# A change to a kernel

A Trainium2 kernel in Tile. Each change is traced through the code before it is run; then its result is given, and at the end why.

## The inputs

From the reference program:

~~~python
D_MODEL = 1024
BATCH = 1
SEQ = 128
DEPTH = 2
DEC_BATCH = 1
DEC_SEQ = 1024
PAST_LEN = 128
GRID_W = 64
N_HEADS = 8
N_KV_HEADS = 2
HEAD_DIM = 64
ATTN_WIDTH = N_HEADS * HEAD_DIM
KV_WIDTH = N_KV_HEADS * HEAD_DIM
CONV_WIDTH = D_MODEL // 4
CONV_GROUPS = 4
CONV_KSIZE = 31
HYENA_WIDTH = D_MODEL // 4
HYENA_ORDER = 2
HYENA_SHORT = 3
HYENA_POS_BANDS = 16
HYENA_POS_DIM = 1 + 2 * HYENA_POS_BANDS
HYENA_FILTER_HIDDEN = 64
HYENA_MIN_DECAY = math.log(1e-2) / 1.5
HYENA_MAX_DECAY = math.log(1e-2) / 0.3
MIX_WIDTH = ATTN_WIDTH + CONV_WIDTH + HYENA_WIDTH
IN_WIDTH = ATTN_WIDTH + 2 * KV_WIDTH + 2 * CONV_WIDTH + (HYENA_ORDER + 1) * HYENA_WIDTH
IN_SPLITS = (ATTN_WIDTH, ATTN_WIDTH + KV_WIDTH, ATTN_WIDTH + 2 * KV_WIDTH,
             ATTN_WIDTH + 2 * KV_WIDTH + 2 * CONV_WIDTH)
FFN_DIM = 2816
FFN_KSIZE = 3
ROPE_BASE = 10000.0
NORM_EPS = 1e-6
Q_BLOCK = 128
kernel_name = "hybrid_conv_gqa_hyena_prefix_dit_step"
~~~

The reference program's inputs, by name, type and shape:

~~~text
x_prompt: float32 [1, 128, 1024]
x_sample: float32 [1, 1024, 1024]
cache_k: float32 [1, 2, 128, 2, 64]
cache_v: float32 [1, 2, 128, 2, 64]
c: float32 [1, 1024]
c_ctx: float32 [1024]
norm1: float32 [2, 1024]
norm2: float32 [2, 1024]
w_mod: float32 [2, 1024, 6144]
b_mod: float32 [2, 6144]
w_in: float32 [2, 1024, 2048]
q_norm: float32 [2, 64]
k_norm: float32 [2, 64]
conv_dw_w: float32 [2, 31, 256]
conv_dw_b: float32 [2, 256]
conv_gn_w: float32 [2, 256]
conv_gn_b: float32 [2, 256]
conv_pw_w: float32 [2, 256, 256]
conv_pw_b: float32 [2, 256]
hy_short_w: float32 [2, 3, 768]
hy_short_b: float32 [2, 768]
hy_f_w1: float32 [2, 33, 64]
hy_f_b1: float32 [2, 64]
hy_f_w2: float32 [2, 64, 64]
hy_f_b2: float32 [2, 64]
hy_f_w3: float32 [2, 64, 1024]
hy_f_b3: float32 [2, 1024]
hy_freq: float32 [2, 64]
hy_bias: float32 [2, 2, 256]
w_o: float32 [2, 1024, 1024]
ffn_w_up: float32 [2, 1024, 5632]
ffn_dw_w: float32 [2, 3, 5632]
ffn_dw_b: float32 [2, 5632]
ffn_w_down: float32 [2, 2816, 1024]
final_norm: float32 [1024]
~~~

## The kernel

This version passes the check below. Parts that the changes do not touch are left out, as marked.

~~~python
import math
from contextlib import ExitStack
import numpy as np
import concourse.bass as bass
import concourse.tile as tile
from concourse import mybir
F32 = mybir.dt.float32
F32R = mybir.dt.float32r
AF = mybir.ActivationFunctionType
ALU = mybir.AluOpType
AX = mybir.AxisListType
DM = 1024
NP = 128
L = 1024
NT = NP + L
DEPTH = 2
EPS = 1e-6
SQH = math.sqrt(0.5)
SEG = [(0, 384), (384, 768), (768, 1152)]
PARTS = {0: [(0, 0, 128), (1, 128, 384)], 1: [(1, 384, 768)], 2: [(1, 768, 1152)]}
V_N1, V_N2, V_BMOD, V_QN, V_KN, V_CW, V_CB, V_GW, V_GB, V_PB = 0, 8, 16, 64, 65, 66, 128, 130, 132, 134
V_SW, V_SB, V_FW, V_FB, V_FN, NV = 136, 154, 160, 292, 336, 344
RESIDUES = [0, 4, 2, 6, 1, 5, 3, 7]
PAIRS = [(0, 4), (2, 6), (1, 3), (5, 7)]
MIX = [6, 7, 4, 5, 0, 1, 2, 3]
def _split(a):
    a = np.asarray(a, np.float64)
    m, e = np.frexp(a)
    hi = np.ldexp(np.round(m * 4096.0) / 4096.0, e)
    lo = a - hi
    m, e = np.frexp(lo)
    lo = np.ldexp(np.round(m * 4096.0) / 4096.0, e)
    return hi.astype(np.float32), lo.astype(np.float32)
def _constants():
# ... lines 35 to 43 left out
    def pack(mats, pairs):
        out = []
        for pr in pairs:
            h = [_split(m) for r in pr for m in mats[r]]
            out.append(np.concatenate([x[0] for x in h] + [x[1] for x in h], axis=1))
        return np.stack(out)
    c["dftf"] = pack(fwd, [(q, q + 4) for q in range(4)])
    c["dfti"] = pack(inv, PAIRS)
    o = []
    for r in range(8):
        h = [_split(m) for m in flt[r]]
        o.append(np.concatenate([x[0] for x in h] + [x[1] for x in h], axis=1))
    c["dfte"] = np.stack(o)
    th = math.pi * ((2 * k + 1) * p % 512) / 256.0
    h = [_split(m) for m in (np.cos(th), -np.sin(th))]
    hi_ = [_split(m) for m in (np.cos(th).T / NP, -np.sin(th).T / NP)]
    c["dftp"] = np.stack([np.concatenate([x[0] for x in y] + [x[1] for x in y], axis=1) for y in (h, hi_)])
    z, win = [], []
    delta = np.abs(np.linspace(math.log(1e-2) / 1.5, math.log(1e-2) / 0.3, 256, dtype=np.float32))
    for n in (NP, L):
        t = np.linspace(0.0, 1.0, n, dtype=np.float32)[:, None]
        w = np.float32(2.0 * math.pi) * np.arange(n, dtype=np.float32)[:, None] / np.float32(n)
        b = np.linspace(1e-4, 15, 16, dtype=np.float32)[None, :]
        z.append(np.concatenate([t, np.cos(b * w), np.sin(-b * w)], axis=-1).T)
        win.append(np.exp(-t * delta[None, :]))
    c["ztab"] = np.concatenate(z, axis=1).astype(np.float32)
    ws = win[1].reshape(128, 8, 256)
    c["win"] = np.concatenate([ws, win[0][:, None, :]], axis=1).astype(np.float32).reshape(128, 9 * 256)
    inv_f = np.float32(10000.0) ** (-np.arange(0, 32, 2, dtype=np.float32) / np.float32(32))
    t = np.arange(L)
# ... lines 74 to 93 left out
SEGF = [(0, 386, 0, 386), (386, 770, 386, 770), (770, 1154, 770, 1152)]
P2_TAPS, TAPS_PRIO = 6, 300
SIDE_TAPS = 10
OUT_PRIO = 100
ORDER = [([10, 11, 12, 13, 14, 15, 0, 4, 5, 1, 8, 6, 9, 7, 2, 3], 9), ([10, 11, 12, 13, 14, 15, 0, 4, 5, 1, 8, 6, 9, 7, 2, 3], 9)]
MX_LAG = 1
def MX_NOW(j, half):
    return j == 0 and half == 0
class Kern:
    def __init__(self, ctx, tc, ins, outs, dbg=None):
        self.tc, self.nc, self.i, self.o = tc, tc.nc, ins, outs
        self.dbg = dbg or {}
        self.one = ctx.enter_context(tc.tile_pool(name="one", bufs=1))
        self.wp = ctx.enter_context(tc.tile_pool(name="wp", bufs=2))
        self.sm = ctx.enter_context(tc.tile_pool(name="sm", bufs=2))
        self.dp = ctx.enter_context(tc.tile_pool(name="dp", bufs=1, space=bass.MemoryType.DRAM))
        self.pa = ctx.enter_context(tc.tile_pool(name="pa", bufs=1, space=bass.MemoryType.PSUM))
        self.n = 0
        self.kept = {}
        self.wl_eng = tc.nc.gpsimd
        self.norm_pool = (2, 5)
    def uid(self):
        self.n += 1
        return self.n
    def ring(self, ctx, name, m, t, side=None):
        r = {}
        if m:
            r["m"] = self.pool(ctx, name + "m", m, side)
        r["t"] = self.psum(ctx, name + "t", t, side)
        return r
    def psum(self, ctx, name, bufs, side=None):
        return ctx.enter_context(self.tc.tile_pool(name=name, bufs=bufs, space=bass.MemoryType.PSUM, side=side, reuse_waits="tile"))
    def use(self, r):
        self.r = r
    def stream(self, gen, r):
        while True:
            old, self.r = self.r, r
            try:
                x = next(gen, Kern)
            finally:
                self.r = old
            if x is Kern:
                return
            yield x
    def pool(self, ctx, name, bufs, side=None):
        return ctx.enter_context(self.tc.tile_pool(name=name, bufs=bufs, side=side, reuse_waits="tile"))
    def M(self, name, dt=F32):
        return self.r["m"].tile([128, 512], dt, tag="m", name=name)
    def T(self, name):
        return self.r["t"].tile([128, 512], F32, tag="t", name=name)
    def N(self, name, tag, bufs, dt=F32):
        return (self.rp if tag == "rp" else self.np).tile([128, 384], dt, tag=tag, name=name, bufs=bufs)
    def A(self, name):
        return self.pa.tile([128, 512], F32, tag="t", name=name)
    def small(self, shape, name, dt=F32, bufs=2):
        return self.sm.tile(shape, dt, tag=name, name=name, bufs=bufs)
    def dram(self, shape, name):
        return self.dp.tile(shape, F32, name=name, tag=name)
    def dump(self, name, ap, off=None):
        if name in self.dbg:
            d = self.dbg[name]
            self.nc.sync.dma_start(d if off is None else off(d), ap)
    def act(self, out, in_, f=AF.Identity, **k):
        return self.nc.scalar.activation(out, in_, f, **k)
    def tt(self, out, a, b, op, eng=None):
        return (eng or self.nc.vector).tensor_tensor(out, a, b, op=op)
    def add(self, out, a, b, eng=None):
        return self.tt(out, a, b, ALU.add, eng)
    def sub(self, out, a, b, eng=None):
        return self.tt(out, a, b, ALU.subtract, eng)
    def mul(self, out, a, b, eng=None):
        return self.tt(out, a, b, ALU.mult, eng)
    def stt(self, out, a, s, b, op0, op1, eng=None):
        return (eng or self.nc.vector).scalar_tensor_tensor(out, a, s, b, op0=op0, op1=op1)
    def soon(self):
        return self.tc.high_priority(offset=OUT_PRIO)
    def hilo(self, hi, lo, src, hi_eng="act", lo_eng=None):
        if hi_eng == "act":
            self.nc.scalar.copy(hi, src)
        else:
            hi_eng.tensor_copy(hi, src)
        self.tt(lo, src, hi.bitcast(F32), ALU.subtract, lo_eng)
    def mm(self, out, l, r, start, stop):
        self.nc.tensor.matmul(out, l, r, start=start, stop=stop)
    def mm3(self, out, lh, ll, rh, rl, start, stop):
        self.mm(out, lh, rh, start, False)
        self.mm(out, lh, rl, False, False)
        self.mm(out, ll, rh, False, stop)
    def tr(self, out, in_):
        n = in_.shape[0]
        self.nc.tensor.transpose(out, in_, self.ident[:n, :n])
    def const(self, out, name, k):
        if (name, k) in self.kept:
            self.nc.sync.dma_start(out.bitcast(F32), self.kept[name, k][:])
        else:
            self.nc.gpsimd.dma_start(out, self.i[name][k])
            d = self.kept[name, k] = self.dram(list(out.shape), f"{name}{k}r")
            self.nc.sync.dma_start(d[:], out.bitcast(F32))
    def wload(self, src):
        nc = self.nc
        raw = self.wp.tile([128, 512], F32, tag="wr", name="wraw", bufs=2)
        wh = self.wp.tile([128, 512], F32R, tag="wh", name="whi", bufs=4)
        wl = self.wp.tile([128, 512], F32R, tag="wl", name="wlo", bufs=4)
        nc.sync.dma_start(raw[:], src)
        self.hilo(wh[:], wl[:], raw[:], lo_eng=self.wl_eng)
        return wh, wl
    def wqueue(self, srcs, ahead=2, prio=0):
        q, got, pos = list(srcs), [], [0]
        def get(more=ahead):
            k = pos[0]
            pos[0] += 1
            while len(got) < min(len(q), k + 1 + more):
                with self.tc.high_priority(offset=prio):
                    got.append(self.wload(q[len(got)]))
            w, got[k] = got[k], None
            return w
        return get
    def dense(self, w, xh, xl, name, by_seg=False, order=range(8), segs=SEG, tick=None):
        ts = [self.T(name) for _ in segs]
        def part(h, wh, wl, t, a, b):
            for k in range(4):
                n = 4 * h + k
                c = order[n]
                self.mm3(t[:, : b - a], wh[:, 128 * k : 128 * k + 128], wl[:, 128 * k : 128 * k + 128],
                         xh[c][:, a:b], xl[c][:, a:b], n == 0, n == 7)
# ... lines 219 to 231 left out
    def setup(self):
        nc, i = self.nc, self.i
        cst = self.one.tile([128, 262], F32, name="cst")
# ... lines 235 to 237 left out
        self.eps = self.one.tile([128, 3], F32, name="eps")
        nc.vector.memset(self.eps[:, 0:1], EPS)
        nc.vector.memset(self.eps[:, 1:2], 64 * EPS)
        nc.vector.memset(self.eps[:, 2:3], 1.0)
        self.ones = self.eps[:, 2:3].to_broadcast([128, 64])
        cd = self.one.tile([128, 16], F32, name="cd")
        nc.sync.dma_start(cd[:], i["cond"])
        self.vec = []
        for l in range(DEPTH):
            v = self.one.tile([128, NV], F32, name=f"vec{l}")
            nc.sync.dma_start(v[:], i["vec"][l])
            self.vec.append(v)
        self.modT = [self.one.tile([128, 2, 48], F32, name=f"mod{l}") for l in range(DEPTH)]
        self.aff = [self.one.tile([128, 2, 2, 8], F32, name=f"aff{l}") for l in range(DEPTH)]
        self.cwh = [self.one.tile([128, 62], F32, name=f"cwh{l}") for l in range(DEPTH)]
        self.cws = [self.one.tile([128, 30], F32, name=f"cws{l}") for l in range(DEPTH)]
        self.gnh = [self.one.tile([128, 4], F32, name=f"gnh{l}") for l in range(DEPTH)]
        for l in range(DEPTH):
            nc.vector.tensor_scalar(self.cwh[l][:], self.vec[l][:, V_CW : V_CW + 62], 0.5, None, op0=ALU.mult)
            h = self.cwh[l][:].rearrange("p (c k) -> p c k", c=2)
            self.add(self.cws[l][:].rearrange("p (c k) -> p c k", c=2), h[:, :, 0:30:2], h[:, :, 1:31:2])
            nc.vector.tensor_scalar(self.gnh[l][:], self.vec[l][:, V_GW : V_GW + 4], 0.5, None, op0=ALU.mult)
        self.cpad = self.one.tile([128, 8, 32], F32, name="cpad")
        nc.gpsimd.memset(self.cpad[:], 0.0)
        self.act(self.cpad[:, :, 0:2], cd[:].rearrange("p (a b) -> p a b", a=8), AF.Silu)
        self.hidD = self.dram([128, NT], "hidD")
        self.khD = [self.dram([2, 4, 128, 1024], f"khD{l}") for l in range(DEPTH)]
# ... lines 265 to 273 left out
        self.kpD = self.dram([128, 128], "kpD")
# ... lines 275 to 277 left out
    def mod(self, l, b, wm, n):
        nc, m = self.nc, None
        for k0 in range(0, 8, n):
            ws = []
            for k in range(k0, k0 + n):
                w = wm.tile([128, 2048], F32, tag="wm", name="wmod")
# ... lines 284 to 290 left out
            if m is None:
                m = wm.tile([128, 512], F32, tag="modm", name="modm", bufs=1)
# ... lines 293 to 304 left out
        for which, bank, off, nv in ((0, 0, 8, V_N1), (1, 2, 32, V_N2)):
# ... lines 306 to 310 left out
    def rms_acc(self, acc, c, x, seg, eng=None):
        a, b = seg
        self.rms_add(acc[:, a:b], x[:, a:b], c == 0, eng)
    def rms_add(self, acc, x, first, eng):
        if first:
            self.act(acc, x, AF.Square)
        else:
            m = self.M("sq")[:, : x.shape[-1]]
            self.act(m, x, AF.Square)
            self.add(acc, acc, m, eng)
    def rms_of(self, acc, seg):
        nc = self.nc
        a, b = seg
        t = self.A("rms")
        for j in range(3):
            self.mm(t[:, 2 * j : 2 * j + 2], acc[:, a + 128 * j : a + 128 * j + 128], self.inv1k, True, True)
        sd = self.small([128, 3], "sd")
        self.act(sd[:], t[:, 0:6].rearrange("p (a b) -> p a b", b=2)[:, :, 0], AF.Sqrt, bias=self.eps[:, 0:1])
        rr = self.small([128, 3], "rr")
        nc.vector.reciprocal(rr[:], sd[:])
        return rr
    def rms_rows(self, rr):
        R = self.A("rmsb")
        for j in range(3):
            self.mm(R[:, 128 * j : 128 * j + 128], rr[:, j : j + 1].to_broadcast([128, 128]), self.ident, True, True)
        m = self.N("rms", "nsq", 3)
        self.nc.scalar.copy(m[:], R[:, :384])
        return m
    def norm_seg(self, l, which, x, rr, hh, hl, s):
        nc, sh, g = self.nc, 0 if which == 0 else 24, self.nc.gpsimd
        a, b = SEG[s]
        R = self.rms_rows(rr)
        for c in range(8):
            y, xc = self.N("nt", "nw", 4), x(c, a, b)
            hi, lo = hh[c][:, a:b], hl[c][:, a:b]
            AB = [(u - a, v - a, self.aff[l][:, which, cond, c : c + 1], self.modT[l][:, cond, sh + c : sh + c + 1]) for cond, u, v in PARTS[s]]
# ... lines 347 to 358 left out
        def part(h, n, t, s):
            a, b = SEG[s]
            for k in range(4):
                for n_, t_ in zip(n, t):
                    wh, wl = ws[n_][h]
                    self.mm3(t_[:, : b - a], wh[:, 128 * k : 128 * k + 128], wl[:, 128 * k : 128 * k + 128],
                             hh[4 * h + k][:, a:b], hl[4 * h + k][:, a:b], h + k == 0, h == 1 and k == 3)
        def norm(s, rr):
            self.norm_seg(l, which, x, rr, hh, hl, s)
# ... lines 368 to 391 left out
    def sums64(self, xs, t=None, n0=0):
        t = self.A("s64") if t is None else t
        n = n0
        for x in xs:
            for j in range(0, x.shape[-1], 128):
                self.mm(t[:, 2 * n : 2 * n + 2], x[:, j : j + 128], self.sel, True, True)
                n += 1
        return t[:, : 2 * n].rearrange("p (n e) -> p n e", e=2)
    def bcast64(self, r, n0, n1, name):
        R = self.A(name)
        for j in range(n0, n1):
            for u in range(2):
                self.mm(R[64 * u : 64 * u + 64, 128 * (j - n0) : 128 * (j - n0) + 128],
                        r[:, j, u : u + 1].to_broadcast([128, 64]), self.ident, True, True)
        return R
    def sin(self, y, n):
        nc = self.nc
        MAG = 12582912.0
# ... lines 410 to 419 left out
    def filter_mlp(self, fp):
        nc, i = self.nc, self.i
        z, n = fp.tile([128, NT], F32, tag="z", name="z"), fp.tile([128, 384], F32, tag="sn", name="sn")
        y = [fp.tile([128, NT], F32, tag="y0", name="y0"), z]
        hw = fp.tile([128, 259], F32, tag="hw", name="hw")
# ... lines 425 to 438 left out
    def filt_taps(self, l, o, r):
# ... lines 440 to 442 left out
        else:
            w = f.p.tile([128, 256], F32, tag="win", name="win", bufs=2)[:]
# ... lines 445 to 456 left out
        x = f.p.tile([128, 1024], F32R, tag="fe", name="eos", bufs=2)
        self.hilo(x[:, 0:512], x[:, 512:1024], eo[:])
        return x
    def filt_mat(self, p, r, bufs, keep=True):
        t = p.tile([128, 768], F32R, tag="fm", name="fmt", bufs=bufs)
        if keep:
            self.const(t[:], "dfte", r)
        else:
            self.nc.gpsimd.dma_start(t[:], self.i["dfte"][r])
        return t
    def filt(self, l, fp, eng=None, mats=None):
        nc = self.nc
        class f:
            p = fp
            hid = fp.tile([65, NT], F32, tag="fhid", name="fhid", bufs=1)
# ... lines 472 to 479 left out
        for o in range(2):
            f.w3[o] = fp.tile([65, 512], F32, tag="fw3", name="fw3", bufs=1)
# ... lines 482 to 485 left out
            f.hb[o] = fp.tile([1, 256], F32, tag="fhb", name="fhb", bufs=1)
# ... lines 487 to 490 left out
    def filt_one(self, l, o, eng):
        nc, f = self.nc, self.f
        xs = {}
        def two(name):
            t = f.p.tile([128, 1024], F32, tag="fb", name=name, bufs=7)
            return t[:, 0:512], t[:, 512:1024]
        def comp(r, c):
            x, mt = xs[r]
            t = self.T("fc")
            for half in range(2):
                m = c + half
                self.mm3(t[:, 256 * half : 256 * half + 256], mt[:, 128 * m : 128 * m + 128], mt[:, 384 + 128 * m : 512 + 128 * m],
                         x[:, 256 * half : 256 * half + 256], x[:, 512 + 256 * half : 768 + 256 * half], True, True)
            return t
        def load(r):
            xs[r] = (self.filt_taps(l, o, r), f.mats[r] if o == 0 and f.mats else self.filt_mat(f.p, r, 3 - l))
        def ahead(r):
            n = RESIDUES.index(r) + 1
            if n < 8:
                load(RESIDUES[n])
# ... lines 511 to 548 left out
        A, B = self.M("fA")[:], self.M("fB")[:]
        C, D = d1i, d3r
# ... lines 551 to 557 left out
        def v(x):
            return x.rearrange("p (c x) -> p c x", c=2)
        for n, (E, X, sc) in enumerate(((E0, O0, 1.0), (E2, O2, 1.0))):
            t = f.p.tile([128, 1024], F32, tag="fb", name="fK", bufs=7)
# ... lines 562 to 566 left out
        for n, sc in ((2, SQH), (3, -SQH)):
            t = f.p.tile([128, 1024], F32, tag="fb", name="fK", bufs=7)
# ... lines 569 to 574 left out
    def filt_prompt(self, l, o, eng=None):
        nc, f = self.nc, self.f
        x = self.filt_taps(l, o, 8)
        F = f.p.tile([128, 768], F32R, tag="fm", name="fmt", bufs=3 - l)
# ... lines 579 to 588 left out
    def H(self, name, dt=F32):
        return self.hy.tile([128, 1024], dt, tag="h", name=name)
    def short(self, l, m, ts):
        nc, v = self.nc, self.vec[l]
        raw = self.hs.tile([128, 1156], F32, tag="raw", name="raw", bufs=1)
# ... lines 594 to 601 left out
        z = self.hs.tile([128, 1156], F32, tag="zs", name="zs", bufs=3)
# ... lines 603 to 608 left out
    def to_tokens(self, zz, ra, rb):
        t = self.T("tok")
        for u, r in enumerate((ra, rb)):
            for c in range(2):
                self.tr(t[:, 256 * u + 128 * c : 256 * u + 128 * c + 128], zz[c][:, 129 + r : 1153 : 8])
        return t
    def to_tokens_p(self, zz):
        t = self.T("tokp")
        for c in range(2):
            self.tr(t[:, 128 * c : 128 * c + 128], zz[c][:, 0:128])
        return t
    def hy_v(self, zz):
        self.u = {}
        for q in (0, 2, 1, 3):
            t = self.to_tokens(zz, q, q + 4)
            x = self.H("u", F32R)
            self.hilo(x[:, 0:512], x[:, 512:1024], t[:])
            for n, r in enumerate((q, q + 4)):
                self.u[r] = (x[:, 256 * n : 256 * n + 256], x[:, 512 + 256 * n : 768 + 256 * n])
        t = self.to_tokens_p(zz)
        self.up = self.hq.tile([128, 512], F32R, tag="up", name="up", bufs=1)
        self.hilo(self.up[:, 0:256], self.up[:, 256:512], t[:, 0:256])
    def hy_g1(self, zz):
        nc = self.nc
        t = self.to_tokens_p(zz)
        g = self.M("g1")
        nc.scalar.copy(g[:, :256], t[:, :256])
        nc.sync.dma_start(self.g1D[4, :, :256], g[:, :256])
        for n, (ra, rb) in enumerate(PAIRS):
            t = self.to_tokens(zz, ra, rb)
            g = self.M("g1")
            nc.scalar.copy(g[:], t[:])
            nc.sync.dma_start(self.g1D[n], g[:])
            yield
    def load_g1(self, n):
        g = self.hq.tile([128, 512], F32, tag="g1", name="g1l", bufs=1)
        w = 512 if n < 4 else 256
        self.nc.sync.dma_start(g[:, :w], self.g1D[n, :, :w])
        return g[:, :w]
    def hy_prompt(self, l, o):
        nc = self.nc
        FG = self.hq.tile([128, 1024], F32R, tag="fm", name="pmat", bufs=2)
        for n in range(2):
            self.const(FG[:, 512 * n : 512 * n + 512], "dftp", n)
        F, G = FG[:, 0:512], FG[:, 512:1024]
        X = self.T("xp")
# ... lines 655 to 657 left out
        K = self.hq.tile([128, 1024], F32, tag="kh", name="khatp", bufs=2)
# ... lines 659 to 661 left out
        def v(x):
            return x.rearrange("p (c x) -> p c x", c=2)
        K = v(K[:, :512])
# ... lines 665 to 676 left out
    def hy_conv(self, l, o, mid):
        nc = self.nc
        def v2(x):
            return x.rearrange("p (c x) -> p c x", c=2)
        def sw(x):
            return v2(x)[:, ::-1, :]
        def v4(t):
            return t[:].rearrange("p (n x) -> p n x", n=4)
        def two(name):
            t = self.H(name)
            return t[:, 0:512], t[:, 512:1024]
        def part(F, n, r):
            t = self.T("ft")
            uh, ul = self.u[r]
            for c in range(2):
                j = 128 * (2 * n + c)
                self.mm3(t[:, 256 * c : 256 * c + 256], F[:, j : j + 128], F[:, 512 + j : 640 + j], uh, ul, True, True)
            return t
        def sd(q):
            F = self.hq.tile([128, 1024], F32R, tag="fm", name="fmat", bufs=2)
            self.const(F[:], "dftf", q)
            a = part(F, 0, q)
            m = self.M("ta")
            nc.scalar.copy(m[:], a[:])
            b = part(F, 1, q + 4)
            s, d = two("sd")
            self.add(s, m[:], b[:])
            self.sub(d, m[:], b[:])
            return s, d
# ... lines 706 to 722 left out
        A, C, B, D = (t[:, 256 * k : 256 * k + 256] for k in range(4))
# ... lines 724 to 727 left out
        J, K_ = two("jk")
# ... lines 729 to 733 left out
        Y = []
        for n in range(4):
            X = self.H("X")
# ... lines 737 to 747 left out
            K = self.hq.tile([128, 1024], F32, tag="kh", name="khat", bufs=2)
            nc.sync.dma_start(K[:], self.khD[l][o, n])
            def kb(c):
                return K[:, 512 * c : 512 * c + 512].unsqueeze(1).to_broadcast([128, 2, 512])
# ... lines 752 to 777 left out
        V, W = two("vw")
# ... lines 779 to 793 left out
        for n in range(4):
            Z = self.H("Z")
# ... lines 796 to 808 left out
            F = self.hq.tile([128, 1024], F32R, tag="fm", name="imat", bufs=2)
# ... lines 810 to 817 left out
    def hyena(self, l, za, zb):
# ... lines 819 to 821 left out
        def mid0():
            t = self.hy_prompt(l, 0)
            m = self.M("u2p")
            self.mul(m[:, 0:256], t[:, 0:256], self.load_g1(4))
            self.up = self.hq.tile([128, 512], F32R, tag="up", name="up", bufs=1)
            self.hilo(self.up[:, 0:256], self.up[:, 256:512], m[:, 0:256])
# ... lines 828 to 841 left out
        def mid1():
            for c in range(2):
                g = self.hs.tile([128, 1156], F32, tag="zs", name="g2", bufs=3)
                nc.sync.dma_start(g[:, :1153], self.g2D[c])
                g2.append(g)
                out.append(self.hs.tile([128, NT], F32, tag="zs" if c else "raw", name="hyo", bufs=3 if c else 1))
# ... lines 848 to 870 left out
    def mix_out(self, l, c, x, a, b):
        nc = self.nc
        for p in range(0, b - a, 512):
            n = min(512, b - a - p)
            h, lo = self.M("mh", F32R), self.M("ml", F32R)
            self.hilo(h[:, :n], lo[:, :n], x[:, p : p + n])
            nc.sync.dma_start(self.mixD[l][0, c, :, a + p : a + p + n], h[:, :n].bitcast(F32))
            nc.sync.dma_start(self.mixD[l][1, c, :, a + p : a + p + n], lo[:, :n].bitcast(F32))
        self.dump(f"mix{l}", x, lambda d: d[:, c, a:b])
# ... lines 880 to 892 left out
    def normed(self, l, ts, w, scale, eps, done, dst):
# ... lines 894 to 910 left out
        for s in range(3):
            R = self.bcast64(sd, 3 * s, 3 * s + 3, "nr")
# ... lines 913 to 918 left out
    def do_q(self, l, j, ts):
        return self.normed(l, ts, self.vec[l][:, V_QN : V_QN + 1], 1.0, self.eps[:, 1:2],
                           lambda x: self.nc.sync.dma_start(self.qpD[j], x), lambda p, a, b: self.qD[j, p, :, a:b])
    def do_k(self, l, ts):
        nc = self.nc
        def done(x):
            nc.sync.dma_start(self.kpD[:], x)
            nc.sync.dma_start(self.o["nk"][l], x)
        yield from self.normed(l, ts, self.vec[l][:, V_KN : V_KN + 1], 1.0 / 64, self.eps[:, 0:1], done, lambda p, a, b: self.kD[p, :, a:b])
        m, hi, lo = self.N("ck", "rp", 4), self.N("ckh", "rp", 4, F32R), self.N("ckl", "rp", 4, F32R)
        nc.sync.dma_start(m[:, :128], self.i["ckT"][l])
        self.hilo(hi[:, :128], lo[:, :128], m[:, :128])
        nc.sync.dma_start(self.kD[0, :, L:NT], hi[:, :128].bitcast(F32))
        nc.sync.dma_start(self.kD[1, :, L:NT], lo[:, :128].bitcast(F32))
    def do_v(self, l, ts):
        nc = self.nc
        ms = []
        for s in range(3):
            with self.soon():
                m = self.N("vraw", "nw", 4)
                nc.scalar.copy(m[:], ts[s][:, :384])
# ... lines 940 to 957 left out
    def do_gate(self, ts):
        ms = []
        for t in ts:
            with self.soon():
                m = self.N("th", "nw", 4)
                self.act(m[:], t[:, :384], AF.Tanh, scale=0.5)
            ms.append(m)
        return ms
    def do_glu(self, l, c, th, ta):
        for s, (a, b) in enumerate(SEG):
            with self.soon():
                self.stt(th[s][:], th[s][:], 1.0, ta[s][:, :384], ALU.add, ALU.mult)
            self.nc.sync.dma_start(self.uD[c, :, a:b], th[s][:])
    def open_short(self):
        self.hctx = ExitStack()
        self.hs = self.pool(self.hctx, f"hs{self.uid()}", 1, "right")
    def phase1(self, l, x, pre):
        nc = self.nc
        with ExitStack() as ctx:
            with self.tc.high_priority(offset=P4_PRIO[0] + 40):
                self.np = self.pool(ctx, f"np{l}", 1)
                hp = self.pool(ctx, f"h{l}", 8)
                hh = [hp.tile([128, NT], F32R, tag="hh", name="hh") for _ in range(8)]
                hl = [hp.tile([128, NT], F32R, tag="hl", name="hl") for _ in range(8)]
            self.wl_eng = nc.vector
            self.rp = self.pool(ctx, f"rp{l}", 1)
            main = self.ring(ctx, f"p{l}", 2, 4)
# ... lines 985 to 990 left out
            def tick(n):
                next(post, None)
                if n % 3 < 2 and bg is not None:
                    next(bg, None)
            for k, m in enumerate(order):
# ... lines 996 to 1001 left out
                if m == 11:
# ... lines 1003 to 1007 left out
                    self.cs = cp.tile([128, 2 * L], F32, tag="cs", name="cs")
# ... lines 1009 to 1050 left out
    def open_attention(self, l):
        nc = self.nc
        self.actx = ctx = ExitStack()
        self.sp = self.psum(ctx, f"S{l}", 1, "right")
        kp = self.pool(ctx, f"kv{l}", 1, "right")
        self.K1, self.K2 = [], []
        for g in range(2):
            r = slice(64 * g, 64 * g + 64)
            t = kp.tile([128, NT], F32R, tag=f"ka{g}", name="k1")
            nc.gpsimd.dma_start(t[0:64, :].bitcast(F32), self.kD[0, r, :])
            nc.gpsimd.dma_start(t[64:128, :].bitcast(F32), self.kD[1, r, :])
            self.K1.append(t)
            t = kp.tile([66, NT], F32R, tag=f"kb{g}", name="k2")
            nc.gpsimd.memset(t[64:66, :].bitcast(F32), 1.0)
            nc.gpsimd.dma_start(t[0:64, :].bitcast(F32), self.kD[0, r, :])
            self.K2.append(t)
        self.qp = kp
        self.cp = self.pool(ctx, f"cv{l}", 1, "right")
    def phase2(self, l, mods):
        nc = self.nc
        with ExitStack() as ctx:
            tp = self.pool(ctx, f"tp{l}", 1)
            self.ap = self.pool(ctx, f"at{l}", 1)
            kp = self.pool(ctx, f"v{l}", 1)
            main = {"m": self.pool(ctx, f"g{l}", 5), "t": self.pa}
            side = {"m": self.pool(ctx, f"gc{l}", 3), "t": self.pa}
# ... lines 1077 to 1079 left out
            V = self.V = kp.tile([128, 18, 64], F32, tag="v", name="vt")
            nc.sync.dma_start(V[:, 0:16, :], self.vD[:].rearrange("p a b e -> p (a b) e"))
            nc.sync.dma_start(V[:, 16:18, :], self.i["cv"][l].rearrange("p (b e) -> p b e", b=2))
            bgs = [self.stream(self.prompt_attention(l, kp), side), self.stream(self.tapped_conv(l, tp, self.cp), side)]
            if mods is not None:
                bgs.append(self.stream(mods(wm), side))
# ... lines 1086 to 1090 left out
    def prompt_attention(self, l, kp):
        nc = self.nc
        KP = []
        for g in range(2):
            t = kp.tile([128, 128], F32, tag=f"kp{g}", name="kpt")
            for u in range(2):
                nc.sync.dma_start(t[64 * u : 64 * u + 64, :], self.kpD[64 * g : 64 * g + 64, :])
            KP.append(t)
        VP = kp.tile([128, 128], F32, tag="vp", name="vpt")
        nc.sync.dma_start(VP[:], self.vpD[:])
        for j in range(4):
            g = j // 2
            qp, P = self.M("qp"), self.M("pp")
            nc.sync.dma_start(qp[:, :128], self.qpD[j])
            rs = self.small([128, 2], "prs")
            for hd in range(2):
                r = slice(64 * hd, 64 * hd + 64)
                t = self.T("sp")
                self.mm(t[:, :128], qp[r, :128], KP[g][r, :], True, True)
                nb = self.small([128, 1], "pnb")
                nc.vector.tensor_reduce(nb[:], t[:, :128], op=ALU.max, axis=AX.X)
                nc.vector.tensor_scalar(nb[:], nb[:], -1.0, None, op0=ALU.mult)
                self.act(P[:, 128 * hd : 128 * hd + 128], t[:, :128], AF.Exp, bias=nb[:], accum_out=rs[:, hd : hd + 1])
            nc.vector.reciprocal(rs[:], rs[:])
            yield
            for hd in range(2):
                p = P[:, 128 * hd : 128 * hd + 128]
                nc.vector.tensor_scalar(p, p, rs[:, hd : hd + 1], None, op0=ALU.mult)
            t = self.T("ppt")
            for hd in range(2):
                self.tr(t[:, 128 * hd : 128 * hd + 128], P[:, 128 * hd : 128 * hd + 128])
            m = self.M("ppm")
            nc.scalar.copy(m[:, :256], t[:, :256])
            t = self.T("avp")
            for hd in range(2):
                self.mm(t[64 * hd : 64 * hd + 64, :128], VP[:, 64 * g : 64 * g + 64], m[:, 128 * hd : 128 * hd + 128], True, True)
            if self.dbg:
                x = self.M("dbg")
# ... lines 1129 to 1132 left out
    def maxes(self, j):
        nc, g, Q = self.nc, j // 2, []
        for u in range(2):
            r = slice(64 * u, 64 * u + 64)
            a = self.qp.tile([128, L], F32R, tag="q1", name="q1", bufs=4)
            b = self.qp.tile([66, L], F32R, tag="q2", name="q2", bufs=4)
# ... lines 1139 to 1144 left out
        def put(b, half, n):
            t = self.sp.tile([128, 512], F32, tag="S", name="mxt", bufs=3)
            for k in range(4):
                self.tr(t[0:2, 128 * k : 128 * k + 128], n[:, k, :].bitcast(F32))
            nc.scalar.copy(b[64:66, 512 * half : 512 * half + 512], t[0:2, :])
        for half in range(2):
            for a, b in Q:
                m3 = self.small([128, 4, 3], "mx3")
                for k in range(4):
                    i = 512 * half + 128 * k
                    for s in range(3):
                        S = self.sp.tile([128, 512], F32, tag="S", name="S", bufs=3)
                        self.mm(S[:, :384], a[:, i : i + 128], self.K1[g][:, 384 * s : 384 * s + 384], True, True)
                        nc.vector.tensor_reduce(m3[:, k, s : s + 1], S[:, :384], op=ALU.max, axis=AX.X)
                    if k == MX_LAG and tail:
                        put(*tail)
                        tail = None
                    if k == 3:
                        mx, n = self.small([128, 4], "mx"), self.small([128, 4, 2], "nmx", F32R)
                        nc.vector.tensor_reduce(mx[:], m3[:], op=ALU.max, axis=AX.X)
                        nc.vector.tensor_scalar(n[:, :, 0], mx[:], -1.0, None, op0=ALU.mult)
                        self.stt(n[:, :, 1], mx[:], -1.0, n[:, :, 0].bitcast(F32), ALU.mult, ALU.subtract)
                        tail = b, half, n
                        if MX_NOW(j, half):
                            put(*tail)
# ... lines 1170 to 1174 left out
    def attention(self, l, bgs):
        nc, ap, K1, K2, V = self.nc, self.ap, self.K1, self.K2, self.V
        pend, acc, fins, part, held = [], {}, [], [], {}
        def gather(j, half, c, P):
            k = c % 2
            if c < 2:
                held[k] = P
            elif j == 3 and half == 1 and c == 8:
                part.append(P)
            else:
                if c < 4:
                    part.append(ap.tile([128, 1024], F32, tag=f"e{k}", name="es", bufs=1))
                self.add(part[k][:], held[k][:] if c < 4 else part[k][:], P[:], None if k else nc.gpsimd)
        def drain(n):
            while len(pend) > n:
                j, half, c, P = pend.pop(0)
                g = j // 2
                if c == 0:
                    acc[0] = [self.sq.tile([128, 512], F32, tag=f"av{u}", name=n) for u, n in enumerate(("av", "avs"))]
                o, sm = acc[0]
                for u in range(2):
                    self.mm(o[64 * u : 64 * u + 64, :], V[:, 2 * c + g, :], P[:, 512 * u : 512 * u + 512], c == 0, c == 8)
                if c == 8:
                    fins.append(self.finish(l, j, half, acc[0], list(part), j == 3 and half == 1))
                    part.clear()
        Q = self.first
        for j in range(4):
            g = j // 2
            cur, mg, nxt = Q, self.maxes(j + 1) if j < 3 else iter(()), None
            for half in range(2):
                for c in range(9):
                    S = self.sq.tile([128, 2, 512], F32, tag="st", name="st")
                    for k, (K, n) in enumerate(((K1[g], 128), (K2[g], 66))):
                        for u in range(2):
                            self.mm(S[:, u, :], K[:n, 128 * c : 128 * c + 128], cur[u][k][:n, 512 * half : 512 * half + 512], k == 0, k == 1)
                    P = ap.tile([128, 1024], F32, tag="p", name="p", bufs=5)
                    self.act(P[:], S[:].rearrange("p a b -> p (a b)"), AF.Exp)
                    nxt = next(mg, nxt)
                    pend.append((j, half, c, P))
# ... lines 1214 to 1220 left out
            Q = nxt
# ... lines 1222 to 1227 left out
    def finish(self, l, j, half, av, part, last):
        nc = self.nc
        O, S = self.M("av"), self.M("sums")
        nc.scalar.copy(O[:], av[0][:])
        for n, x in enumerate(part):
            for u in range(2):
                self.mm(av[1][64 * u : 64 * u + 64, :], self.ones, x[:, 512 * u : 512 * u + 512], n == 0, n == len(part) - 1)
        nc.scalar.copy(S[:], av[1][:])
        if last:
            t = self.T("rs")
            for k in range(4):
                self.mm(t[:, 2 * k : 2 * k + 2], S[:, 128 * k : 128 * k + 128], self.sel4, True, True)
            rr = self.small([128, 4, 2], "rs")
            nc.vector.reciprocal(rr[:], t[:, 0:8].rearrange("p (k u) -> p k u", u=2))
            R = self.bcast64(rr, 0, 4, "orr")
        else:
            d, e = self.dram([2, 512], f"sums{l}{j}{half}"), self.dram([2, 512], f"sumr{l}{j}{half}")
            nc.sync.dma_start(d[:], S[0:128:64, :])
            n = self.small([128, 8], "ns")
            nc.sync.dma_start(n[:], d[:].rearrange("u (p e) -> (u p) e", e=8))
            yield
            yield
            nc.vector.reciprocal(n[:], n[:])
            nc.sync.dma_start(e[:].rearrange("u (p e) -> (u p) e", e=8), n[:])
            R = self.M("orr")
# ... lines 1253 to 1259 left out
    def taps(self, l, tp):
        nc, v, w = self.nc, self.vec[l], self.cwh[l]
        n = 584
        for c in range(2):
            U = tp.tile([128, 1198], F32, tag="cu", name="cu", bufs=1)
            for p, q in ((0, 15), (143, 158), (1182, 1198)):
                nc.gpsimd.memset(U[:, p:q], 0.0)
            nc.sync.dma_start(U[:, 15:143], self.uD[c, :, 0:128])
            nc.sync.dma_start(U[:, 158:1182], self.uD[c, :, 128:NT])
            e, d = U[:].rearrange("p (m u) -> p u m", u=2)[:, 0, :], U[:].rearrange("p (m u) -> p u m", u=2)[:, 1, :]
            D = tp.tile([128, 598], F32, tag="cd2", name="cd2", bufs=1)
            O = tp.tile([128, 1168], F32, tag="ca", name="ca", bufs=1)
            y0, y1 = O[:].rearrange("p (m u) -> p u m", u=2)[:, 0, :], O[:].rearrange("p (m u) -> p u m", u=2)[:, 1, :]
            h = w[:, 31 * c : 31 * c + 31]
            def low():
                return self.tc.high_priority(offset=-TAPS_PRIO)
            with low():
                self.sub(D[:], e[:, 1:599], d[:, 0:598])
                self.sub(e[:, 0:599], e[:, 0:599], d[:, 0:599])
            yield
            Z = None
            for k in range(16 - SIDE_TAPS, 16):
                y = tp.tile([128, n], F32, tag="cz" if Z is None else "cy", name="cz", bufs=1 if Z is None else 2)
                self.act(y[:], e[:, k : k + n], AF.Copy, scale=h[:, 2 * k : 2 * k + 1])
                if Z is None:
                    Z = y
                else:
                    self.add(Z[:], Z[:], y[:], nc.gpsimd)
            for k in range(16):
                with low():
                    s = h[:, 30:31] if k == 15 else self.cws[l][:, 15 * c + k : 15 * c + k + 1]
                    if k == 0:
                        nc.vector.tensor_scalar(y0, d[:, 0:n], s, v[:, V_CB + c : V_CB + c + 1], op0=ALU.mult, op1=ALU.add)
                    else:
                        self.stt(y0, d[:, k : k + n], s, y0, ALU.mult, ALU.add)
                yield
            for k in range(15):
                with low():
                    self.stt(y1, D[:, k : k + n], h[:, 2 * k + 1 : 2 * k + 2], y1 if k else y0, ALU.mult, ALU.add)
                yield
            for k in range(16 - SIDE_TAPS):
                with low():
                    self.stt(y0, e[:, k : k + n], h[:, 2 * k : 2 * k + 1], y0, ALU.mult, ALU.add)
                yield
            if Z is not None:
# ... lines 1305 to 1308 left out
    def tapped_conv(self, l, tp, cp):
        for n, _ in enumerate(self.taps(l, tp)):
            if n % P2_TAPS == 0:
                yield
        yield from self.conv(l, cp)
    def conv(self, l, cp):
        nc, v, h = self.nc, self.vec[l], self.gnh[l]
        def tile(name, tag, bufs=2, dt=F32):
            return cp.tile([128, 384], dt, tag=tag, name=name, bufs=bufs)
        wh, wl = self.wload(self.i["pw"][l])
        sd, ds = self.small([128, 18, 2], "csd", bufs=1), []
        for s, (a, b) in enumerate(SEG):
            for c in range(2):
                d = tile("cd", "cd", 6)
                nc.sync.dma_start(d[:], self.cD[c, :, a:b])
                t = self.T("mu")
                self.mm(t[:, :384], self.blk, d[:], True, True)
                self.sub(d[:], d[:], t[:, :384])
                q = tile("csq", "csq")
                self.act(q[:], d[:], AF.Square)
                ds.append(d)
                yield
                n = 3 * len(ds) - 3
                nc.vector.tensor_copy(sd[:, n : n + 3, :], self.sums64([q]))
                yield
        self.act(sd[:], sd[:], AF.Sqrt, scale=1.0 / 64, bias=self.eps[:, 0:1])
        nc.vector.reciprocal(sd[:], sd[:])
        yield
        for s, (a, b) in enumerate(SEG):
            xs = []
            for c in range(2):
                d, q, n = ds[2 * s + c], tile("csq", "csq"), 6 * s + 3 * c
                R = self.bcast64(sd, n, n + 3, "cr")
# ... lines 1342 to 1357 left out
    def phase3(self, l, bgf):
# ... lines 1359 to 1361 left out
        x = self.x = [xp.tile([128, NT], F32, tag=f"x{c}", name="xt") for c in range(8)]
        self.acc = xp.tile([128, NT], F32, tag="acc", name="acc")
        with ExitStack() as ctx:
# ... lines 1365 to 1367 left out
            for c in (3, 6, 7, 4, 5, 0, 1, 2):
                mp = self.pool(ctx, f"mix{l}{c}", 1, "right")
                mh[c], ml[c] = (mp.tile([128, NT], F32R, tag=t, name=t) for t in ("mh", "ml"))
# ... lines 1371 to 1390 left out
    def free_x(self):
        self.xs.close()
    def phase4(self, l):
        nc, v, x = self.nc, self.vec[l], self.x
        with ExitStack() as ctx:
            with self.tc.high_priority(offset=P3_PRIO[0] + 40):
                self.np = self.pool(ctx, f"np4{l}", 1)
                hp = self.pool(ctx, f"f{l}", 8)
                hh = [hp.tile([128, NT], F32R, tag="hh", name="hh") for _ in range(8)]
                hl = [hp.tile([128, NT], F32R, tag="hl", name="hl") for _ in range(8)]
# ... lines 1401 to 1403 left out
            pd = [fp.tile([128, 1156], F32, tag=f"pd{k}", name="pd") for k in range(2)]
# ... lines 1405 to 1419 left out
            for kind, c in order:
                if kind == "u":
                    last, us = c == 21, []
                    g = [fp.tile([128, 1154], F32R, tag=t, name=t, bufs=3) for t in ("gh", "gl")]
                    for n, m in enumerate((c + 22, c)):
                        u = fp.tile([128, 1154], F32, tag="u", name="fu", bufs=3)
# ... lines 1426 to 1446 left out
    def up_in(self, p, ts, segs):
        for t, (a, b) in zip(ts, segs):
            for u, v, o in ((a, min(b, 128), 1), (max(a, 128), b, 2)):
                if u < v:
                    self.nc.scalar.copy(p[:, u + o : v + o], t[:, u - a : v - a])
    def up_out(self, l, m, n, p, us, a, b, g):
        v, f = self.vec[l], V_FW + 3 * m
        u = us[n][:, a:b]
        self.act(u, p[:, a + 1 : b + 1], AF.Identity, scale=v[:, f + 1 : f + 2], bias=v[:, V_FB + m : V_FB + m + 1])
        self.stt(u, p[:, a:b], v[:, f : f + 1], u, ALU.mult, ALU.add)
        self.stt(u, p[:, a + 2 : b + 2], v[:, f + 2 : f + 3], u, ALU.mult, ALU.add)
        if n == 0:
            self.act(u, u, AF.Silu)
        else:
            y = us[0][:, a:b]
            self.mul(y, y, u)
            self.hilo(g[0][:, a:b], g[1][:, a:b], y)
    def down(self, l, w, k, segs, gg, last):
        x = self.x
        for mm in range(2):
# ... lines 1467 to 1483 left out
    def final(self):
        v = self.vec[0]
        with ExitStack() as ctx:
            with self.tc.high_priority(offset=FIN_PRIO[0] + 40):
                self.np = self.pool(ctx, "npf", 1)
            for s, (a, b) in enumerate(SEG):
                with self.tc.high_priority(offset=FIN_PRIO[s]):
                    rr = self.rms_of(self.acc, (a, b))
                with self.tc.high_priority(offset=FIN_PRIO[s] - 30 if s < 2 else 0):
                    R = self.rms_rows(rr)
# ... lines 1494 to 1503 left out
    def run(self):
        nc = self.nc
        self.setup()
        def x0(c, a, b):
            m = self.N("x0", "rp", 4)
            nc.sync.dma_start(m[:, : b - a], self.i["xT"][:, c, a:b])
            return m[:, : b - a]
# ... lines 1511 to 1514 left out
        self.acc = fp.tile([128, NT], F32, tag="acc", name="acc")
        with ExitStack() as ctx:
# ... lines 1517 to 1520 left out
            mats["win"] = dp.tile([128, 9 * 256], F32, tag="win", name="wins")
# ... lines 1522 to 1526 left out
            def sums(c, segs):
                for a, b in segs:
                    t = xr.tile([128, 384], F32, tag="x", name="xr")
                    nc.sync.dma_start(t[:], self.i["xT"][:, c, a:b])
                    self.rms_add(self.acc[:, a:b], t[:], c == 0, nc.gpsimd)
# ... lines 1532 to 1540 left out
        def mods0(wm):
            for l, b in ((0, 1), (0, 2), (1, 0)):
                yield from self.mod(l, b, wm, 2)
        def mods1(wm):
            for b in (1, 2):
                yield from self.mod(1, b, wm, 2)
# ... lines 1547 to 1558 left out
    def cols(v):
        return v.reshape(-1, 128).T
# ... lines 1561 to 1581 left out
    def pieces(w, m):
        return w.reshape(DEPTH, 2, 4, 128, m, 128).transpose(0, 4, 1, 3, 2, 5).reshape(DEPTH, m, 2, 128, 512)
# ... lines 1584 to 1601 left out
_OUTS = {"y": (128, 8, NT), "nk": (DEPTH, 128, 128), "nv": (DEPTH, 128, 128)}
def _unpack(r):
    y = r["y"].transpose(2, 1, 0).reshape(NT, DM)
    nk = r["nk"].reshape(DEPTH, 2, 64, 128).transpose(0, 3, 1, 2)[None]
    nv = r["nv"].reshape(DEPTH, 2, 64, 128).transpose(0, 3, 1, 2)[None]
    f = np.ascontiguousarray
    return f(y[None, :NP]), f(y[None, NP:]), f(nk), f(nv)
def build(tc, ins, outs, dbg=None):
    with ExitStack() as ctx:
        Kern(ctx, tc, ins, outs, dbg).run()
def kernel(**inputs):
    import concourse.bacc as _bacc
    import concourse.tile as _tile
    from concourse.bass_utils import run_bass_kernel_spmd as _run
    arrays = {f"in_{k}": v for k, v in _pack(inputs).items()}
    nc = _bacc.Bacc("TRN2", target_bir_lowering=False, num_devices=1)
    ins = {k[3:]: nc.dram_tensor(k, v.shape, F32, kind="ExternalInput").ap() for k, v in arrays.items()}
    outs = {k: nc.dram_tensor(f"out_{k}", s, F32, kind="ExternalOutput").ap() for k, s in _OUTS.items()}
    with _tile.TileContext(nc, schedule_with_timeline_sim=True) as tc:
        build(tc, ins, outs)
    r = _run(nc, [arrays], core_ids=[0])
    return _unpack({k: r.results[0][f"out_{k}"] for k in _OUTS})
~~~

## The check

Each version is built for the chip and then run in the instruction-level simulator with its race detector on. The run must end, and the outputs must be finite and agree with the reference within bounds. A version can fail by a data race, a semaphore race, a deadlock, NaN or inf, wrong values, a read of memory that it has not written, or a refusal by the build. The simulator fills memory that was never written with NaN and refuses most reads of bytes that still belong to an earlier tile. Tile gives a tile its slot at its first write; tiles of one tag take their slots in the order in which the code first writes them, while other ready work may be reordered; a deadlock over slots is found when the kernel is built. The race detector takes semaphore waits and drains, with what follows from them, as order. Queue order serves between TensorE's matmuls and transposes, except in the row-tile case below; on another engine it does not order a compute instruction's write after an earlier compute instruction's read, whatever the distance. It also counts as data races, when nothing orders them, two engines on one PSUM bank and 32-partition quadrant, reads included; two matmuls from different row tiles of one tiling mode into one bank and quadrant; and two Pool instructions in which different Q7 cores both read or both write the same 16 partitions, the cores being counted from each operand's start partition. A wait on an engine's compute instruction covers its earlier compute instructions. Most reads of SBUF or PSUM bytes last written under another tensor's name are refused, padding included.

## Change 1, to the kernel above

~~~diff
--- before.py
+++ after.py
@@ -96,7 +96,7 @@
 SIDE_TAPS = 10
 OUT_PRIO = 100
 ORDER = [([10, 11, 12, 13, 14, 15, 0, 4, 5, 1, 8, 6, 9, 7, 2, 3], 9), ([10, 11, 12, 13, 14, 15, 0, 4, 5, 1, 8, 6, 9, 7, 2, 3], 9)]
-MX_LAG = 1
+MX_LAG = 2
 def MX_NOW(j, half):
     return j == 0 and half == 0
 class Kern:
@@ -1092,9 +1092,10 @@
         nc = self.nc
         KP = []
         for g in range(2):
-            t = kp.tile([128, 128], F32, tag=f"kp{g}", name="kpt")
+            t = kp.tile([128, 2, 128], F32, tag=f"kp{g}", name="kpt")
             for u in range(2):
-                nc.sync.dma_start(t[64 * u : 64 * u + 64, :], self.kpD[64 * g : 64 * g + 64, :])
+                nc.gpsimd.memset(t[64 * u : 64 * u + 64, 1 - u, :], 0.0)
+                nc.sync.dma_start(t[64 * u : 64 * u + 64, u, :], self.kpD[64 * g : 64 * g + 64, :])
             KP.append(t)
         VP = kp.tile([128, 128], F32, tag="vp", name="vpt")
         nc.sync.dma_start(VP[:], self.vpD[:])
@@ -1103,19 +1104,21 @@
             qp, P = self.M("qp"), self.M("pp")
             nc.sync.dma_start(qp[:, :128], self.qpD[j])
             rs = self.small([128, 2], "prs")
-            for hd in range(2):
-                r = slice(64 * hd, 64 * hd + 64)
-                t = self.T("sp")
-                self.mm(t[:, :128], qp[r, :128], KP[g][r, :], True, True)
-                nb = self.small([128, 1], "pnb")
-                nc.vector.tensor_reduce(nb[:], t[:, :128], op=ALU.max, axis=AX.X)
+            yield
+            t = self.T("sp")
+            self.mm(t[:, :256], qp[:, :128], KP[g][:].rearrange("p a b -> p (a b)"), True, True)
+            with self.soon():
+                nb = self.small([128, 2], "pnb")
+                nc.vector.tensor_reduce(nb[:], t[:, :256].rearrange("p (a b) -> p a b", a=2), op=ALU.max, axis=AX.X)
                 nc.vector.tensor_scalar(nb[:], nb[:], -1.0, None, op0=ALU.mult)
-                self.act(P[:, 128 * hd : 128 * hd + 128], t[:, :128], AF.Exp, bias=nb[:], accum_out=rs[:, hd : hd + 1])
-            nc.vector.reciprocal(rs[:], rs[:])
-            yield
-            for hd in range(2):
-                p = P[:, 128 * hd : 128 * hd + 128]
-                nc.vector.tensor_scalar(p, p, rs[:, hd : hd + 1], None, op0=ALU.mult)
+                for hd in range(2):
+                    self.act(P[:, 128 * hd : 128 * hd + 128], t[:, 128 * hd : 128 * hd + 128], AF.Exp, bias=nb[:, hd : hd + 1], accum_out=rs[:, hd : hd + 1])
+                nc.vector.reciprocal(rs[:], rs[:])
+                for hd in range(2):
+                    p = P[:, 128 * hd : 128 * hd + 128]
+                    nc.vector.tensor_scalar(p, p, rs[:, hd : hd + 1], None, op0=ALU.mult)
+            yield
+            yield
             t = self.T("ppt")
             for hd in range(2):
                 self.tr(t[:, 128 * hd : 128 * hd + 128], P[:, 128 * hd : 128 * hd + 128])
@@ -1161,9 +1164,10 @@
                         tail = None
                     if k == 3:
                         mx, n = self.small([128, 4], "mx"), self.small([128, 4, 2], "nmx", F32R)
-                        nc.vector.tensor_reduce(mx[:], m3[:], op=ALU.max, axis=AX.X)
-                        nc.vector.tensor_scalar(n[:, :, 0], mx[:], -1.0, None, op0=ALU.mult)
-                        self.stt(n[:, :, 1], mx[:], -1.0, n[:, :, 0].bitcast(F32), ALU.mult, ALU.subtract)
+                        with self.soon():
+                            nc.vector.tensor_reduce(mx[:], m3[:], op=ALU.max, axis=AX.X)
+                            nc.vector.tensor_scalar(n[:, :, 0], mx[:], -1.0, None, op0=ALU.mult)
+                            self.stt(n[:, :, 1], mx[:], -1.0, n[:, :, 0].bitcast(F32), ALU.mult, ALU.subtract)
                         tail = b, half, n
                         if MX_NOW(j, half):
                             put(*tail)
~~~

### Trace

1. The diff, hunk by hunk.
- `MX_LAG` goes from 1 to 2, which moves `put(*tail)` in `maxes` from k=1 to k=2. It touches PSUM tag `S` (3 slots), tag `nmx` (2 slots) and rows 64:66 of `q2`.
- `KP[g]` grows to [128, 2, 128] F32, with two GpSimd memsets and two DMAs per g.
- `prompt_attention` gets one K=128 matmul into `t[:, :256]`, `nb` becomes [128, 2], the scaling of P moves before the yields, and there are three yields instead of one. It touches `side["m"]` (3 slots), `pa` tag `t` (1 slot), `prs` and `pnb`.
- The three Vector operations at k=3 in `maxes` get priority `OUT_PRIO`.

2. `MX_LAG`. The order of (half, head) is (0,0), (0,1), (1,0), (1,1). `tail` is set at k=3 and consumed by `if k == MX_LAG and tail` in the next group. With k in 0..3, k=2 is still reached before k=3 overwrites `tail`. Is the `n` held by `tail` overwritten first? The next `nmx` tile is written at k=3, after the put, and has a second slot. Each `S` tile is reduced at once into `m3`, so `mxt` taking a slot after the nine `S` tiles of k=0..2 waits only on earlier readers. For j=0, half=0, `MX_NOW` puts at once. The yields and the final flush (lines 1170 to 1174) are left out. The last tail never met a following group under either value.

3. Does the later put fall behind a reader of `b[64:66]`? In `attention`, `mg = self.maxes(j + 1)` is advanced during j, while the score matmuls read `cur`, the Q of j. The rows for j+1 are read only after `Q = nxt`. The move is one k step inside one generator. The driving of `maxes(0)` for `self.first` is left out.

4. Coverage of `KP[g]`. For u=0 the memset writes `t[0:64, 1, :]` and the DMA writes `t[0:64, 0, :]`. For u=1 the memset writes `t[64:128, 0, :]` and the DMA writes `t[64:128, 1, :]`. All four blocks are written under the name `kpt` before the matmul, and Tile makes that reader wait for them. The rows grow from 512 to 1024 bytes, 1 KiB over both g, and the phase total cannot be formed.

5. Pool neighbours. The four memsets alternate between start partition 0 and start partition 64, 64 partitions each. The check counts cores from each operand's start partition. If that means the cores begin at 0 for each operand, partitions 0:16 are always served by core 0 and partitions 64:80 also always by core 0. The two memsets of one tile share no partition. Between `kp0` and `kp1` equal partitions come with equal starts, so the same core. Other Pool work nearby is `self.add(part[k][:], ...)` and `self.add(Z[:], Z[:], y[:], nc.gpsimd)`, on 128 partitions from 0, and `nc.gpsimd.memset(U[:, p:q], 0.0)`. These map partition 64 to core 4, against core 0 for the new memset, but they touch other tiles and other bytes. The passing line `nc.gpsimd.memset(t[64:66, :].bitcast(F32), 1.0)` already starts at 64, which does not prove the case, since its neighbours differ. Whether the detector compares partitions without bytes is not shown, so this remains a risk. The Trainium skill, "GPSIMD Engine Reference", warns about one core reading what another core wrote in the previous Pool instruction. No Pool instruction reads `KP`.

6. The merged matmul. `qp[:, :128]` is [128 head dims, 128 tokens], with head 0 on rows 0:64 and head 1 on rows 64:128. The moving operand is [128, 256]. Columns 0:128 hold K on rows 0:64 and zeros below, giving head 0 scores. Columns 128:256 hold zeros on top and K below, giving head 1 scores. All of `qp[:, :128]` comes from `qpD[j]` and is finite, so the zero products add nothing. The output of 256 F32 is 1024 bytes, inside the 2 KiB bank that the Trainium skill, "PSUM — Partial Sum Buffer", sets as the limit. `start` is True. The two row-tiled matmuls are replaced by one full tile.

7. Softmax. The reduce over [128, 2, 128] along X yields [128, 2], the same form as `tensor_reduce(mx[:], m3[:], ...)` with [128, 4, 3] into [128, 4]. The bias `nb[:, hd : hd + 1]` is a [128, 1] F32 SBUF operand at byte 0 or 4. Vector and Scalar both read the bank of `t`. Each Exp depends on `nb`, which depends on the reduce, so the readers are ordered. The reciprocal follows both `accum_out` writes, and each scaling follows it. The arithmetic equals the earlier version.

8. What is held over the new yields? At the first yield, `qp` is written, `P` and `rs` are declared but unwritten, so one `m` slot is taken. `t = self.T("sp")` comes after that yield, and all its readers are traced before the next one, so the single `pa` slot is never held across a yield. At the second and third yields, `qp` has its last reader traced and `P` holds one slot.

9. Can another stream exhaust `side["m"]` and form a cycle? A cycle needs another stream's write to wait for `qp` or `P`, whose release needs a `pa` slot that comes later in write order than the waiting work. The printed part of `conv` uses `cp` tiles, `T("mu")`, `sums64` and `bcast64`, and `taps` uses `tp`. The printed part of `mod` uses `wm`. `finish` draws `O`, `S` and `R` from the current ring, and `main` has its own pool `g{l}`. Any M use in lines 1342 to 1357, in `mod` and in lines 1129 to 1132 is left out. The earlier version held `P` over one yield already, and the occupancy at any yield is still one slot of three. Within a trip: `qp` slot, `P` slot, `ppm` third slot, then `mix_out` style tiles, if used, reuse `qp` and `P`, both already consumed.

10. Stream length. The visible yields rise from 4 to 12. How `bgs` are advanced and drained (lines 1086 to 1090, 1214 to 1227) is left out. `tapped_conv` yields far more often: `taps` gives 1+16+15+6 = 38 per c, 76 over both c, about 13 after division by 6, and `conv` adds at least 13. The twelve visible steps stay under a stream that already completes, if streams advance together or are drained.

11. Priority. `self.soon()` changes only scheduling preference. Dependencies on `m3`, `mx`, `n` and `t` remain with Tile's semaphores.

12. Weighing. No certain fault appears. The possible ones, in order met: a build-time slot cycle or lack of space from unseen lines, then a Pool core race report on the memsets from partition 64. The riskiest new access is the matmul's read of all of `KP[g]`, closed by `nc.gpsimd.memset(t[64 * u : 64 * u + 64, 1 - u, :], 0.0)` with the DMA beside it. The forecast is a pass.

Verdict before the run: it passes the check (chance of passing: 80 in 100).

### Result

The version passed the check. It also gave the right result on a Trainium2 chip.

## Why change 1 passed

A near version failed with a data race:

~~~text
PsumBankConflict: PSUM bank conflict (core 0): PE WRITE(sp_4310) and the earlier PE WRITE(sp_4310) both use PSUM bank 0, partitions 0-31, and nothing orders them: the earlier instruction is PE instruction #1892 and engine PE is only synchronized with PE instructions through #1884. PSUM collision: two Tensor Engine matmuls from different row tiles (stationary operands at SBUF partitions 0 and 64, tiling mode 64x128) write the same PSUM bank quadrant (partitions 0-127 and 0-127) without ordering. The PE array runs different row tiles of one tiling mode concurrently; on trn2 this is NRT error 1004 (PSUM_COLLISION) at 4 or more fp32 columns per matmul and silently wrong sums at 1-2 columns.
[cut]
~~~

From that version to this one:

~~~diff
--- before.py
+++ after.py
@@ -1093,7 +1093,8 @@
         KP = []
         for g in range(2):
-            t = kp.tile([128, 128], F32, tag=f"kp{g}", name="kpt")
+            t = kp.tile([128, 2, 128], F32, tag=f"kp{g}", name="kpt")
             for u in range(2):
-                nc.sync.dma_start(t[64 * u : 64 * u + 64, :], self.kpD[64 * g : 64 * g + 64, :])
+                nc.gpsimd.memset(t[64 * u : 64 * u + 64, 1 - u, :], 0.0)
+                nc.sync.dma_start(t[64 * u : 64 * u + 64, u, :], self.kpD[64 * g : 64 * g + 64, :])
             KP.append(t)
         VP = kp.tile([128, 128], F32, tag="vp", name="vpt")
@@ -1106,7 +1107,5 @@
             yield
             t = self.T("sp")
-            for hd in range(2):
-                r = slice(64 * hd, 64 * hd + 64)
-                self.mm(t[:, 128 * hd : 128 * hd + 128], qp[r, :128], KP[g][r, :], True, True)
+            self.mm(t[:, :256], qp[:, :128], KP[g][:].rearrange("p a b -> p (a b)"), True, True)
             with self.soon():
                 nb = self.small([128, 2], "pnb")
~~~

The weak place is the score tile `t = self.T("sp")`, which now holds both heads in one PSUM bank. The near version filled it with `self.mm(t[:, 128 * hd : 128 * hd + 128], qp[r, :128], KP[g][r, :], True, True)` for hd 0 and 1. The stationary operands `qp[r, :128]` start at partitions 0 and 64, both outputs cover partitions 0-127 of `sp`, and only queue order lies between them. The message names this pair: two writes of `sp_4310` from row tiles at partitions 0 and 64. The deciding rule stands in the message and in the Trainium skill, "PSUM — Partial Sum Buffer", which agree: different row tiles of one tiling mode may not write one bank and quadrant at once.

The original kernel had such K=64 matmuls too, but took a fresh `self.T("sp")` per head from the one-slot pool `pa`, so head 1's matmul waited for the readers of head 0's scores.

This version issues the single K=128 `self.mm(t[:, :256], qp[:, :128], KP[g][:].rearrange("p a b -> p (a b)"), True, True)`, so no second row tile exists. `nc.gpsimd.memset(t[64 * u : 64 * u + 64, 1 - u, :], 0.0)` zeroes the off-diagonal blocks of `KP[g]`, which keeps the heads apart and leaves no byte unwritten. The output is 256 × 4 = 1024 bytes of a 2 KiB bank.

The trace in hindsight. Step 6 decided it: one full-tile matmul replaces the row-tiled pair, on the zeros of step 4. It did not name the collision this avoids, and step 12 ranked the read of `KP[g]` as riskiest.

Step 5 speaks only of the four memsets, for which it holds, in "partitions 0:16 are always served by core 0 and partitions 64:80 also always by core 0": counted from start partition 64, core 0 serves 64:80, but for operands starting at 0 core 4 does, as the step later says. Step 1 is inexact in "the scaling of P moves before the yields": it moves before the second and third, while the first yield stands before the matmul.

The pass settles the Pool race doubt (5), space (4), slot cycles (9) and stream draining (10). Steps 2, 3, 9 and 10 rested on left-out lines.

To carry over. When a change gathers per-head matmul outputs into one PSUM tile, check the start partitions of the stationary operands: K=64 matmuls of one tiling mode from partitions 0 and 64 into one bank and quadrant are not ordered by the TensorE queue. One K=128 matmul against a block-diagonal operand avoids this, provided that every off-diagonal block is zeroed under the tile's name before the read.
